# A change to a kernel

A Trainium2 kernel in Tile. Each change is traced through the code before it is run; then its result is given, and at the end why.

## The inputs

From the reference program:

~~~python
D_MODEL = 2048
BATCH = 1
SEQ = 512
DEPTH = 2
MIX_WIDTH = D_MODEL
EPS = 1e-6
BLOCK = 128
NEG = -1e30
SWA_WIDTH = MIX_WIDTH // 2
SWA_HEAD_DIM = 64
SWA_Q_HEADS = SWA_WIDTH // SWA_HEAD_DIM
SWA_KV_HEADS = 2
SWA_GROUP = SWA_Q_HEADS // SWA_KV_HEADS
WINDOW = 128
MLA_WIDTH = MIX_WIDTH - SWA_WIDTH
MLA_V_DIM = 128
MLA_HEADS = MLA_WIDTH // MLA_V_DIM
MLA_NOPE_DIM = 128
MLA_ROPE_DIM = 64
MLA_QK_DIM = MLA_NOPE_DIM + MLA_ROPE_DIM
Q_LORA_RANK = 384
KV_LORA_RANK = 256
ROPE_THETA = 10000.0
A_Q = SWA_Q_HEADS * SWA_HEAD_DIM
A_KV = SWA_KV_HEADS * SWA_HEAD_DIM
A_GATE = SWA_WIDTH
B_GATE = MLA_WIDTH
IN_WIDTH = A_Q + 2 * A_KV + A_GATE + Q_LORA_RANK + KV_LORA_RANK + MLA_ROPE_DIM + B_GATE
DEPTH_2 = 1
N_META = 16
SB_HEADS = 8
SB_HEAD_DIM = D_MODEL // 16
SB_WIDTH = SB_HEADS * SB_HEAD_DIM
POOL_WINDOWS = (2, 4, 8, 16)
POOL_GROUPS = len(POOL_WINDOWS)
POOL_WIDTH = D_MODEL // 2
POOL_GROUP_DIM = POOL_WIDTH // POOL_GROUPS
Q_BLOCK = 128
RMS_EPS = 1e-6
def setup_inputs(seed=0):
    out = dict(first_inputs(seed))
    for name, value in second_inputs(seed + 1).items():
        if name != "x":
            out[name + "_2"] = value
    return out
def setup_inputs(seed=0):
    import zlib
    import numpy as np
    out = dict(_drawn_inputs(seed))
    spreads = {}
    factors = {'attn_norm_g': 6.916,
     'swa_sinks': 3.745,
     'q_a_norm_g': 8.0,
     'kv_a_norm_g': 8.0,
     'meta_tokens_2': 4.388,
     'norm_gain_2': 5.622,
     'final_gain_2': 2.845}
    for name, (base, spread) in spreads.items():
        noise = np.random.default_rng([zlib.crc32(name.encode()), seed]).standard_normal(out[name].shape)
        drawn = base * np.exp(spread * noise) if base else spread * noise
        out[name] = __import__('jax').numpy.asarray(drawn.astype(out[name].dtype))
    for name, factor in factors.items():
        out[name] = (out[name] * factor).astype(out[name].dtype)
    return out
~~~

## The kernel

This version passes the check below. Parts that the changes do not touch are left out, as marked.

~~~python
import math
from collections import deque
from contextlib import ExitStack
import numpy as np
import concourse.bass as bass
import concourse.tile as tile
from concourse import mybir
from concourse.masks import make_identity
from concourse._compat import with_exitstack
F32 = mybir.dt.float32
F32R = mybir.dt.float32r
AF = mybir.ActivationFunctionType
ALU = mybir.AluOpType
AX = mybir.AxisListType
P = 128
S = 512
NB = S // P
DM = 2048
NC = DM // P
DEPTH = 2
EPS = 1e-6
NEG = -1e30
NM = 16
W = S + NM
HW_ = W // 2
NPAIR = 8
NHEAD = 8
SB = 8
MLA_SCALE = 192.0 ** -0.5
SB_SCALE = 128.0 ** -0.5
SLOPES = [2.0 ** (-8.0 * (h + 1) / 16.0) for h in range(16)]
POOL_W = (2, 4, 8, 16)
GRP = 3
NSLOT = 76
M2 = NM // 2
GPLAIN = 4
EARLYT = 4
HEADS = {("ga", 0): 0, ("ga", 1): 1, ("ga", 3): 2, ("ga", 5): 3, ("ga", 6): 4, ("pu", 0): 5, ("pu", 3): 6, ("pu", 5): 7}
HN = S // 2
NPLAIN = 4
NSPILL = 8
SUMPAIRS = 39
NSIDE = 3
TP_WAIT = 4000
def _order1():
    seq = [("cq", 0), ("cq", 1), ("cq", 2), ("ckv", 0), ("ckv", 1), ("kr", 0)]
    for p in range(4):
        seq += [("pa", p), ("gb", 2 * p), ("pb", p), ("pc", p), ("gb", 2 * p + 1)]
    seq += [("ka", 0), ("va", 0), ("qa", 0)]
    for i in range(1, NPAIR):
        seq += [("qa", i), ("ga", i - 1)]
    return seq + [("ga", NPAIR - 1)]
def _order2():
    seq = [("gp", i) for i in range(8)]
    for g in range(4):
        seq += [("u", 2 * g), ("u", 2 * g + 1), ("pw", g)]
    for kind, n in (("k", SB), ("q", SB), ("v", SB), ("ma", NC), ("mp", NC), ("ga", SB), ("pu", NC), ("au", NC)):
        seq += [(kind, i) for i in range(n)]
    return seq
def _plain(kind, i):
    return kind == "ga" or kind == "gp" and i < GPLAIN
SEQ1 = _order1()
SEQ2 = _order2()
WCOLS = 1024
V_ATTN_G = 0
V_QA_G = V_ATTN_G + DEPTH * NC
V_KV_G = V_QA_G + DEPTH * 3
V_FIN1 = V_KV_G + DEPTH * 2
V_NORM2 = V_FIN1 + NC
V_PSC = V_NORM2 + NC
V_FIN2 = V_PSC + 8
V_SINK = V_FIN2 + NC
V_N = V_SINK + DEPTH * 16
C_COS = 0
C_SIN = C_COS + S
C_DELTA = C_SIN + S
C_DIAG = C_DELTA + 256
C_MASKB = C_DIAG + S
C_NTRI = C_MASKB + S
C_NTRIM = C_NTRI + P
C_NONE = C_NTRIM + P
C_WIN = C_NONE + P
C_ROWM = C_WIN + 240
C_N = C_ROWM + 8
@with_exitstack
def trunk_kernel(ctx, tc, xT, w_in, w_qkv, w_out, w_in2, w_pool, w_aup, w_pup, w_out2, metaT, vec, cst, outT):
    nc = tc.nc
    const = ctx.enter_context(tc.tile_pool(name="const", bufs=1))
    slots = ctx.enter_context(tc.tile_pool(name="slots", bufs=NSLOT))
    wp = ctx.enter_context(tc.tile_pool(name="wp", bufs=3))
    small = ctx.enter_context(tc.tile_pool(name="small", bufs=4))
    psum = ctx.enter_context(tc.tile_pool(name="psum", bufs=1, space=bass.MemoryType.PSUM))
    nc.scalar.preload_act_table_set("natural_log_exp_and_others")
    def slot(name, dt=F32, cols=S):
        t = slots.tile([P, W], dt, tag="s", name=name)
        return t[:, :cols]
    def ps_mm(name, cols=S):
        return psum.tile([P, S], F32, tag="mm", name=name, bufs=4)[:, :cols]
    def ps_at(name, cols=S):
        return psum.tile([P, S], F32, tag="at", name=name, bufs=4)[:, :cols]
    def f32(t):
        return t.bitcast(F32)
    def tt(out, a, b, op):
        nc.vector.tensor_tensor(out, a, b, op)
    def stt(out, a, s, b, op0, op1):
        nc.vector.scalar_tensor_tensor(out, a, s, b, op0, op1)
    def act(out, x, func, bias=0.0, scale=1.0, accum_out=None):
        if accum_out is None:
            nc.scalar.activation(out, x, func, bias=bias, scale=scale)
        else:
            nc.scalar.activation(out, x, func, bias=bias, scale=scale, accum_out=accum_out)
    def halves(t):
        return t.rearrange("p (h c) -> p h c", h=2)
    def real(t):
        return halves(t)[:, :, M2:]
    def split(src, name, cols=S, hi=None, lo=None):
        if hi is None:
            hi = slot(name + "h", F32R, cols)
            lo = slot(name + "l", F32R, cols)
        nc.scalar.copy(hi, src)
        tt(lo, src, f32(hi), ALU.subtract)
        return hi, lo
    clock = [0.0]
    def mm(out, a, b, start, stop, passes=1):
        clock[0] += passes * max(b.free_size() / 2.4, 53.0) + 3.0
        last_pe[0] = nc.tensor.matmul(out, a, b, start=start, stop=stop, skip_group_check=True).ins
    def transp(out, x):
        clock[0] += 110.0
        nc.tensor.transpose(out, x, ident)
    def mm3(out, ah, al, bh, bl, start, stop):
        mm(out, ah, bh, start, False)
        mm(out, ah, bl, False, False)
        mm(out, al, bh, False, stop)
    def mm2(out, a, bh, bl, start, stop):
        mm(out, a, bh, start, False)
        mm(out, a, bl, False, stop)
    vecs = const.tile([P, V_N], F32, name="vecs")
    nc.scalar.dma_start(vecs, vec)
    ident = const.tile([P, P], F32, name="ident")
    make_identity(nc, ident)
    ones = const.tile([P, P], F32, name="ones")
    nc.vector.memset(ones, 1.0)
    ones_r = const.tile([P, P], F32R, name="ones_r")
    nc.vector.tensor_copy(ones_r, ones)
    def vcol(i):
        return vecs[:, i:i + 1]
    wq = deque()
    wready = deque()
    def w_raw(src, n, tag="wr", bufs=3):
        raw = wp.tile([P, WCOLS], F32, tag=tag, name=tag, bufs=bufs)[:, :n]
        nc.sync.dma_start(raw, src)
        return raw
    def load_w_dma():
        src, n = wq.popleft()
        return w_raw(src, n), n
    wsd = tc.dram_tile([SUMPAIRS, 2, P, WCOLS + 16], F32, name="wsd")[:, :, :, :WCOLS]
    presum = deque()
    last_pe = [None, 0]
    def plan_sums(pairs):
        assert len(pairs) <= SUMPAIRS
        for p in range(0, len(pairs), 2):
            ops = []
            for k in range(p, min(p + 2, len(pairs))):
                a11, a12, a21, a22 = pairs[k]
                ops += [(wsd[k, 0], a21, 0), (wsd[k, 1], a21, 0)]
            for k in range(p, min(p + 2, len(pairs))):
                a11, a12, a21, a22 = pairs[k]
                ops += [(wsd[k, 0], a22, 1), (wsd[k, 1], a11, 1)]
            presum.extend(ops)
    def sum_step():
        dst, src, add = presum.popleft()
        kw = {"accum_op": ALU.add} if add else {}
        i = nc.gpsimd.dma_start(dst, src, **kw)
        tc.add_manual_dep(i.ins, last_pe[0].name, mybir.DependencyInfo(
            mybir.DependencyClass.Sync, mybir.DependencyReason.DATA), reason="pace")
    def pair_steps(p, a11, a12, a21, a22, n):
        st = {}
        def raw(name, src, **kw):
            st[name] = w_raw(src, n, **kw)
            return st[name]
        def plus(name):
            tt(st["s"], st["s"], st[name], ALU.add)
            return st["s"]
        make = [lambda: raw("s", wsd[p, 0], tag="ws", bufs=2), lambda: raw("a11", a11), lambda: plus("a11"),
                lambda: raw("a12", a12), lambda: raw("s3", wsd[p, 1]), lambda: plus("a12"), lambda: raw("a22", a22)]
        return [(f, n) for f in make]
    def load_w_split(raw, n):
        hi = wp.tile([P, WCOLS], F32R, tag="wh", name="wh")[:, :n]
        lo = wp.tile([P, WCOLS], F32R, tag="wl", name="wl")[:, :n]
        nc.scalar.copy(hi, raw)
        tt(lo, raw, f32(hi), ALU.subtract)
        wready.append((hi, lo))
    def next_w():
        while len(wready) < 2 and wq:
            if callable(wq[0][0]):
                make, n = wq.popleft()
                load_w_split(make(), n)
            else:
                load_w_split(*load_w_dma())
            last_pe[1] += 1
            if last_pe[1] > 12 and last_pe[1] % 3 and presum:
                sum_step()
        return wready.popleft()
    def gemm(nt, nu, nk, rhs, wide=False, cols=S):
        if wide:
            ps = [ps_mm("mmA", HW_), ps_mm("mmB", HW_)]
            cuts = [slice(0, HW_), slice(HW_, W)]
        else:
            ps = [ps_mm("mm", cols) for _ in range(nt)]
            cuts = None
        n = nu * nk
        for u in range(nu):
            for t in range(nt):
                wh, wl = next_w()
                for h in range(2 if wide else 1):
                    for k in range(nk):
                        c = u * nk + k
                        bh, bl = rhs(c)
                        if wide:
                            bh, bl = bh[:, cuts[h]], bl[:, cuts[h]]
                        out = ps[h if wide else t]
                        if not wide and bh.shape[1] == W:
                            bh, bl, out = real(bh), real(bl), halves(out)
                        sl = slice(k * P, (k + 1) * P)
                        mm3(out, wh[:, sl], wl[:, sl], bh, bl, c == 0, c == n - 1)
                        yield
        return ps
    side = []
    def start_side(g, delay=0.0):
        side.append([g, clock[0] + delay])
    def step(e):
        try:
            e[1] = clock[0] + (next(e[0]) or 0.0)
        except StopIteration:
            side.remove(e)
    def tick():
        for e in side[:NSIDE]:
            if e[1] <= clock[0]:
                step(e)
    def need(ready):
        while not ready():
            e = min(side[:NSIDE], key=lambda e: e[1])
            clock[0] = max(clock[0], e[1])
            step(e)
    def run_gemm(nu, nk, rhs, wide=False, group=1, n=S):
        g = gemm(group, nu, nk, rhs, wide, n)
        while True:
            try:
                next(g)
            except StopIteration as e:
                return e.value if wide or group > 1 else e.value[0]
            tick()
    def t_set(a, b):
        w = a[0].shape[1]
        n = w // 2
        lo, hi = slice(0, n), slice(n, w)
        ra, rb = slot("ra", F32, w), slot("rb", F32, w)
        nc.gpsimd.tensor_tensor(ra, f32(a[0]), f32(a[1]), ALU.add)
        nc.gpsimd.tensor_tensor(rb, f32(b[0]), f32(b[1]), ALU.add)
        t12, t34 = slot("t12", F32, w), slot("t34", F32, w)
        tt(t12[:, lo], ra[:, lo], ra[:, hi], ALU.subtract)
        tt(t34[:, lo], ra[:, hi], rb[:, hi], ALU.subtract)
        tt(t12[:, hi], rb[:, hi], t12[:, lo], ALU.add)
        tt(t34[:, hi], rb[:, lo], t12[:, hi], ALU.subtract)
        p12, p34 = split(t12, "t12", w), split(t34, "t34", w)
        def cut(p, sl):
            return p[0][:, sl], p[1][:, sl]
        return {"t1": cut(p12, lo), "t2": cut(p12, hi), "t3": cut(p34, lo), "t4": cut(p34, hi),
                "b11": cut(a, lo), "b21": cut(b, lo), "b22": cut(b, hi)}
    def run_pair(ts, nk, skip=0):
        n = ts[0]["t1"][0].shape[1] - skip
        z, x, y = ps_mm("z", n), ps_mm("x", n), ps_mm("y", n)
        def prod(ps, key, first, last):
            wh, wl = next_w()
            for k in range(nk):
                sl = slice(k * P, (k + 1) * P)
                bh, bl = ts[k][key]
                mm3(ps, wh[:, sl], wl[:, sl], bh[:, skip:], bl[:, skip:], first and k == 0, last and k == nk - 1)
                tick()
        prod(z, "t1", True, True)
# ... lines 281 to 288 left out
        tt(a, m1, y, ALU.subtract)
        prod(x, "b21", False, True)
        prod(y, "t3", False, True)
        tt(b, y, m1, ALU.subtract)
        prod(z, "b22", False, True)
        prod(y, "t4", False, True)
        return x, (a, z), (y, m1), (b, m5)
    def pair_out(c, sc):
        w = sc.shape[1]
        n = w // 2
        t0, t1 = slot("c0", F32, w), slot("c1", F32, w)
        tt(t0[:, :n], c[0], sc[:, :n], ALU.mult)
        tt(t1[:, n:], c[3][0], c[3][1], ALU.subtract)
        tt(t0[:, n:], c[1][0], c[1][1], ALU.add)
        tt(t0[:, n:], t0[:, n:], sc[:, n:], ALU.mult)
        tt(t1[:, :n], c[2][0], c[2][1], ALU.subtract)
        tt(t1, t1, sc, ALU.mult)
        return t0, t1
    def rsqrt_m(out, m, n):
        t = slot("rs_t", F32, n)
        act(t, m, AF.Ln)
        act(out, t, AF.Exp, scale=-0.5)
        stt(t, out, -0.5, out, ALU.mult, ALU.mult)
        tt(t, t, m, ALU.mult)
        stt(out, t, 1.5, out, ALU.add, ALU.mult)
    def rsqrt_of(out, msum, inv_d, n):
        m = slot("rs_m", F32, n)
        nc.vector.tensor_scalar(m, msum, inv_d, EPS, op0=ALU.mult, op1=ALU.add)
        rsqrt_m(out, m, n)
    def colsum(parts, n=S):
        ah, al = parts
        ps = ps_at("csum", n)
        mm2(ps, ones_r, ah, al, True, True)
        return ps
    class SumSq:
        def __init__(self, name, cols=S):
            self.acc = None
            self.name = name
            self.cols = cols
        def add(self, x, n=None):
            q = slot(self.name + "q", F32, self.cols)
            act(q, x, AF.Square)
            if self.acc is None:
                self.acc = q
            else:
                nc.gpsimd.tensor_tensor(self.acc, self.acc, q, ALU.add)
    def gate_sigmoid(g, name):
        a = slot(name + "a")
        act(a, g, AF.Abs)
        act(a, a, AF.Exp, scale=-1.0)
        act(a, a, AF.Ln, bias=1.0)
        stt(a, g, 0.0, a, ALU.min, ALU.subtract)
        act(a, a, AF.Exp)
        return a
    def gate_silu(ps, r, name):
        g = slot(name + "g")
        tt(g, ps, r, ALU.mult)
        return silu(g, name)
    def silu(g, name):
        a = gate_sigmoid(g, name)
        nc.gpsimd.tensor_tensor(g, g, a, ALU.mult)
        return g
    cos_t = slot("cos_t")
# ... lines 352 to 354 left out
    ident_r = const.tile([P, P], F32R, name="ident_r")
    nc.vector.tensor_copy(ident_r, ident)
    def load_consts1():
        nc.sync.dma_start(cos_t, cst[:, C_COS:C_COS + S])
        nc.sync.dma_start(sin_t, cst[:, C_SIN:C_SIN + S])
        nc.sync.dma_start(delta_t, cst[:, C_DELTA:C_DELTA + 256])
        nc.sync.dma_start(diag_t, cst[:, C_DIAG:C_DIAG + S])
    xd = [tc.dram_tile([P, NC, S], F32, name=f"xd{i}") for i in range(2)]
    def split_g(x, g, name):
        hi = slot(name + "h", F32R)
        lo = slot(name + "l", F32R)
        nc.scalar.mul(hi, x, g)
        stt(lo, x, g, f32(hi), ALU.mult, ALU.subtract)
        return hi, lo
    def swa_prep(kf, vf, res):
        kz = []
        for kv in range(2):
# ... lines 372 to 378 left out
            kz.append((h, l))
        yield 2500
        tp = ps_at("vtp")
        for b in range(NB):
# ... lines 383 to 392 left out
    def swa_pair(i, qps, r, st, nsink, gate, ydst):
# ... lines 394 to 403 left out
        for kv in range(2):
            nc.gpsimd.tensor_scalar(al[:, kv * 256:(kv + 1) * 256], delta_t, -SLOPES[kv * 8 + i], None, op0=ALU.mult)
        yield 4500
        while "vz" not in st:
            yield 500
        kz, vz = st["kz"], st["vz"]
        nm = small.tile([P, 8], F32, tag="nm", name="nm")
        rs = small.tile([P, 8], F32, tag="rs", name="rs")
        es = small.tile([P, 8], F32, tag="es", name="es")
        pts = []
        for b in range(NB):
# ... lines 415 to 429 left out
            pts.append(pt)
            yield 1200
        sk = nsink[:, 2 * i:2 * i + 2].unsqueeze(1).to_broadcast([P, NB, 2])
        tt(es.rearrange("p (b k) -> p b k", k=2), nm.rearrange("p (b k) -> p b k", k=2), sk, ALU.subtract)
# ... lines 434 to 436 left out
        for b in range(NB):
            c0 = P if b == 0 else 0
            v = pts[b].rearrange("p (h k) -> p h k", k=256)[:, :, c0:256]
            nc.vector.tensor_tensor(v, v, rs[:, 2 * b:2 * b + 2].unsqueeze(2).to_broadcast([P, 2, 256 - c0]), ALU.mult)
        yield 4000
        o = [ps_at("o"), ps_at("o")]
        todo = []
        def pv(j, nq, th, tl, first):
            for kv in range(2):
                cs = slice(kv * nq * P, (kv + 1) * nq * P)
                mm2(o[kv][:, j * P:(j + nq) * P], vz[kv][:, j, :], th[:, cs], tl[:, cs], first, j == 3)
        for j in (0, 2, 1, 3):
# ... lines 449 to 452 left out
            for kv in range(2):
                for a in range(nq):
                    src = pts[j + a][:, kv * 256 + (1 - a) * P:kv * 256 + (2 - a) * P]
                    transp(tp[:, (kv * nq + a) * P:(kv * nq + a + 1) * P], src)
            n = 2 * nq * P
            split(tp[:, :n], "", hi=th[:, :n], lo=tl[:, :n])
            if todo:
                pv(*todo.pop())
            todo.append((j, nq, th, tl, j == 0))
            yield TP_WAIT
        pv(*todo.pop())
        while ("a", i) not in gate:
            yield 500
        y = slot("ya")
        for kv in range(2):
# ... lines 468 to 470 left out
            tt(y[on], o[kv][on], y[on], ALU.add)
        nc.gpsimd.tensor_tensor(y, y, gate.pop(("a", i)), ALU.mult)
        ydst[8 + i] = y
    def lora_norm(pss, gcol, name, res):
# ... lines 475 to 477 left out
        parts = split(sq.acc, "cs")
        yield 6000
        cs = colsum(parts)
        rc = slot(name + "r")
# ... lines 482 to 487 left out
    def rope_of(ps, name):
        a = slot(name + "a")
        b = slot(name + "b")
        tt(a, ps, cos_t, ALU.mult)
        for q in range(4):
            src = slice(32 * q, 32 * q + 32)
            d = 32 * (q ^ 1)
            tt(b[d:d + 32], ps[src], sin_t[src], ALU.mult)
        nc.gpsimd.tensor_tensor(a, a, b, ALU.add)
        return a
    def mla_proj_a(cqn, ckvn, res):
        wh, wl = next_w()
# ... lines 500 to 511 left out
        wh, wl = next_w()
# ... lines 513 to 529 left out
        wh, wl = next_w()
# ... lines 531 to 541 left out
    def mla_head(h, pr, kr, gate, ydst):
# ... lines 543 to 547 left out
        nm = small.tile([P, 4], F32, tag="nm4", name="nm4")
        rs = small.tile([P, 4], F32, tag="rs4", name="rs4")
        pts = []
        for i in range(NB):
            n = (i + 1) * P
            sc = ps_at("msc")
            qs = slice(i * P, n)
            mm3(sc[:, :n], qh[:, qs], ql[:, qs], kh[:, :n], kl[:, :n], True, False)
            mm2(sc[:, :n], qr[:, qs], krh[:, :n], krl[:, :n], False, True)
            p = slot("mp")
            nc.vector.tensor_tensor_reduce(p[:, :n], sc[:, :n], diag_t[:, S - n:], -MLA_SCALE, 1e38, ALU.add, ALU.min,
                                           nm[:, i:i + 1])
# ... lines 560 to 562 left out
            pts.append(p)
            yield 1200
        yield 2500
        o = ps_at("mo")
        todo = []
        def pv(js, offs, th, tl):
            for j in js:
                vh, vl = pr["v", j // 2]
                vs = slice((j % 2) * 256 + hh * P, (j % 2) * 256 + hh * P + P)
                cs = slice(offs[j], offs[j] + (NB - j) * P)
                mm3(o[:, j * P:], vh[:, vs], vl[:, vs], th[:, cs], tl[:, cs], j == 0, j == 2)
        for js in ((0,), (1, 3), (2,)):
# ... lines 575 to 585 left out
            if todo:
                pv(*todo.pop())
            todo.append((js, offs, th, tl))
            yield TP_WAIT
        pv(*todo.pop())
        while ("b", h) not in gate:
            yield 500
        y = slot("yb")
        tt(y, o, gate.pop(("b", h)), ALU.mult)
        ydst[h] = y
    def grouped(w, t0, n):
        for u in range(2):
            for t in range(t0, t0 + n):
                wq.append((w[t, u], WCOLS))
    def plan():
# ... lines 601 to 623 left out
        for kind, i in SEQ2:
            if kind == "pw":
                wq.append((w_pool[i], 512))
            elif kind == "au":
                wq.append((w_aup[i], WCOLS))
            elif kind == "pu":
                wq.append((w_pup[i], WCOLS))
            elif not _plain(kind, i):
# ... lines 632 to 654 left out
    def load_consts2():
        for name, src, n in (("maskB", C_MASKB, S), ("tri", C_NTRI, 2 * P), ("none", C_NONE, P), ("nwin", C_WIN, 240)):
            raw = slot("craw", F32, n)
            nc.gpsimd.dma_start(raw, cst[:, src:src + n])
            k2[name] = slot(name, F32R, n)
            nc.gpsimd.tensor_copy(k2[name], raw)
        for name in ("zwh", "zwl"):
            k2[name] = slot(name, F32R, 480)
            nc.gpsimd.memset(f32(k2[name]), 0.0)
        nc.gpsimd.dma_start(rowm, cst[:, C_ROWM:C_ROWM + 8])
    rowm = small.tile([P, 8], F32, tag="rowm", name="rowm", bufs=1)
    def layer(lay, h, rd, x_src, x_dst):
        nsink = small.tile([P, 16], F32, tag="nsink", name="nsink", bufs=2)
        nc.vector.tensor_scalar(nsink, vecs[:, V_SINK + 16 * lay:V_SINK + 16 * lay + 16], -1.0, None, op0=ALU.mult)
        hget = lambda c: h[c]
        def scaled(name, ps=None):
            if ps is None:
                ps = run_gemm(2, 8, hget)
            t = slot(name)
            tt(t, ps, rd["r"], ALU.mult)
            return t
        y = [None] * NC
        ys = [None] * NC
        def yget(c):
            if ys[c] is None:
                need(lambda: y[c] is not None)
                ys[c] = split(y[c], f"y{c}")
                y[c] = None
            return ys[c]
# ... lines 684 to 688 left out
        for kind, i in SEQ1:
            if kind == "cq":
                if i == 0:
                    pss = run_gemm(2, 8, hget, group=GRP)
                    need(lambda: "r" in rd)
                    start_side(lora_norm([scaled("cq", ps) for ps in pss], V_QA_G + 3 * lay, "cqn", st))
# ... lines 695 to 700 left out
            elif kind == "gb":
                gate["b", i] = gate_silu(run_gemm(2, 8, hget), rd["r"], "gb")
            elif kind == "pa":
                need(lambda: "cqn" in st and "ckvn" in st)
                proj[i] = {}
                mla_proj_a(st["cqn"], st["ckvn"], proj[i])
# ... lines 707 to 710 left out
            elif kind == "pc":
                pr = proj.pop(i)
                mla_proj_c(st["ckvn"], pr)
                for hh in range(2):
# ... lines 715 to 719 left out
            elif kind == "qa":
                yget(i)
                start_side(swa_pair(i, run_gemm(2, 8, hget), rd["r"], st, nsink, gate, y))
            elif kind == "ga":
                gate["a", i] = gate_silu(run_gemm(2, 8, hget), rd["r"], "ga")
        sq = SumSq("x")
        if lay == 1:
            sq2 = SumSq("xg")
        res = []
        for j in range(NC):
            xo = slot("xo")
            nc.sync.dma_start(xo, x_src[:, j, :])
            if j == 0:
                first = run_gemm(2, 8, yget, group=GRP)
            ps = first[j] if j < GRP else run_gemm(2, 8, yget)
            xn = slot("xn")
            tt(xn, ps, xo, ALU.add)
            nc.sync.dma_start(x_dst[:, j, :], xn)
            sq.add(xn)
            if lay == 0:
# ... lines 740 to 754 left out
        def scales():
            parts = split(sq.acc, "cs")
            yield 6000
            r1 = slot("r", F32, S)
            if lay == 0:
# ... lines 760 to 764 left out
            cs1 = colsum(parts)
            yield 1500
            cs2 = colsum(parts2)
            m = slot("m2")
            nc.vector.tensor_scalar(m, cs1, EPS / DM, EPS * EPS, op0=ALU.mult, op1=ALU.add)
            stt(m, cs2, 1.0 / DM, m, ALU.mult, ALU.add)
            sr = slot("sr")
            rsqrt_m(sr, m, S)
            sm = slot("sm", F32, NM)
            rsqrt_of(sm, colsum(partsm, NM), 1.0 / DM, NM)
            s = slot("sc2", F32, W)
            nc.scalar.copy(real(s), halves(sr))
            nc.scalar.copy(halves(s)[:, :, :M2], halves(sm))
            rn["s"], rn["sr"] = s, sr
            rsqrt_of(r1, cs1, 1.0 / DM, S)
            rn["r"] = r1
        start_side(scales())
        return res, rn
    sq0 = SumSq("x0")
    h = []
    xs = []
    with tc.manual_schedule(engines={mybir.EngineType.Activation, mybir.EngineType.DVE, mybir.EngineType.SP}):
        def x_load(c):
            xs.append(slot("xs"))
            nc.sync.dma_start(xs[c], xT[:, c, :])
        def x_use(c):
            h.append(split_g(xs[c], vcol(V_ATTN_G + c), "h"))
        x_load(0)
        raw0 = load_w_dma()
        for c in range(1, 8):
            x_load(c)
        raw1 = load_w_dma()
        for c in range(8, 12):
            x_load(c)
        raw2 = load_w_dma()
        for c in range(12, NC):
            x_load(c)
        load_consts1()
        x_use(0)
        load_w_split(*raw0)
        for c in range(1, 4):
            x_use(c)
            sq0.add(xs[c - 1])
        for c in range(4, 8):
            x_use(c)
            sq0.add(xs[c - 1])
        load_w_split(*raw1)
        for c in range(8, 12):
            x_use(c)
            sq0.add(xs[c - 1])
        load_w_split(*raw2)
        for c in range(12, NC):
            x_use(c)
            sq0.add(xs[c - 1])
        sq0.add(xs[NC - 1])
    xs = None
    rd = {}
    def scale0():
        parts = split(sq0.acc, "cs")
        yield 23000
        r = slot("r")
        rsqrt_of(r, colsum(parts), 1.0 / DM, S)
        rd["r"] = r
    start_side(scale0())
    h, rd = layer(0, h, rd, xT, xd[0])
    metas = slot("metas", F32, NM * NC)
    nc.sync.dma_start(metas, metaT)
    mq = slot("mq", F32, NM * NC)
    act(mq, metas, AF.Square)
    metasq = slot("metasq", F32, NM)
    nc.vector.tensor_reduce(metasq, mq.rearrange("p (c t) -> p t c", t=NM), AX.X, ALU.add)
    X2, rd = layer(1, h, rd, xd[0], xd[1])
    h = None
    VM = slot("VM", F32, P)
    zM = slot("zM")
    RM = slot("RM")
    def softplus(z, name):
        t = slot(name, F32, z.shape[1])
        act(t, z, AF.Abs)
        act(t, t, AF.Exp, scale=-1.0)
        act(t, t, AF.Ln, bias=1.0)
        stt(t, z, 0.0, t, ALU.max, ALU.add)
        return t
    WHERE = {0: (0, 0), 1: (1, 0), 3: (1, 384), 2: (2, 0)}
    def sb_head(hd):
        raw = {}
        for kind, n in (("k", W), ("q", S), ("v", W)):
            raw[kind] = slot(kind + "r", F32, n)
            nc.gpsimd.dma_start(raw[kind], qkvd[kind][:, hd, :])
        yield 6000
        kh, kl = split(raw["k"], "k", W)
        qh, ql = slot("qh", F32R), slot("ql", F32R)
        nc.scalar.mul(qh, raw["q"], SB_SCALE)
        stt(ql, raw["q"], SB_SCALE, f32(qh), ALU.mult, ALU.subtract)
        vf = raw["v"]
        nc.gpsimd.tensor_copy(halves(VM[:, hd * NM:(hd + 1) * NM]), halves(vf)[:, :, :M2])
        raw = None
        yield 1500
        vh, vl = v_split(vf)
        yield 600
        zb = [ps_at("zA"), ps_at("zB"), ps_at("zC", 256)]
        def region(j, frm=None):
            frm = j if frm is None else frm
            bk, c0 = WHERE[j]
            return bk, slice(c0 + (frm - j) * P, c0 + (NB - j) * P)
        def ks(j):
            return slice(token(j), token(j) + P)
        mm3(zb[0], kh[:, ks(0)], kl[:, ks(0)], qh, ql, True, False)
        mm(zb[0][:, :P], ident_r, maskB[:, :P], False, True)
        mm3(zb[2], kh[:, ks(2)], kl[:, ks(2)], qh[:, 256:], ql[:, 256:], True, False)
        mm(zb[2][:, :P], ident_r, maskB[:, :P], False, True)
        mm(zb[1], ident_r, maskB, True, False)
        mm3(zb[1][:, :384], kh[:, ks(1)], kl[:, ks(1)], qh[:, 128:], ql[:, 128:], False, False)
        mm3(zb[1][:, 384:], kh[:, ks(3)], kl[:, ks(3)], qh[:, 384:], ql[:, 384:], False, True)
        spf = [softplus(z, "sp") for z in zb]
        spt = [split(t, "sp", t.shape[1]) for t in spf]
        suf = {}
        below = spf[1][:, 384:]
        for j in (2, 1, 0):
            n = (NB - j) * P
            bk, sl = region(j)
            t = slot("suf", F32, n)
            nc.gpsimd.tensor_tensor(t[:, P:], spf[bk][:, sl][:, P:], below, ALU.add)
            nc.gpsimd.tensor_copy(t[:, :P], spf[bk][:, sl][:, :P])
            below = t
            suf[j] = split(t, "suf", n)
        suf[3] = tuple(t[:, 384:] for t in spt[1])
        yield 2500
        zo = (hd % 2) * 240 + 112
        nc.vector.tensor_copy(halves(zwh[:, zo:zo + NM]), halves(f32(kh))[:, :, :M2])
        nc.vector.tensor_copy(halves(zwl[:, zo:zo + NM]), halves(f32(kl))[:, :, :M2])
        win = slice(zo - NM * hd, zo - NM * hd + P)
        pm = ps_at("zm")
        mm3(pm, zwh[:, win], zwl[:, win], qh, ql, True, True)
        if hd == 0:
            nc.scalar.copy(zM, pm)
        else:
            tt(zM, pm, zM, ALU.add)
        yield 6000
        def sp(j, frm=None):
            bk, sl = region(j, frm)
            return spt[bk][0][:, sl], spt[bk][1][:, sl]
        for j in range(NB):
            bk, sl = region(j)
            mm2(zb[bk][:, sl], tri[:, :P], *sp(j), False, True)
            if j < NB - 1:
                n = (NB - 1 - j) * P
                bk, sl = region(j, j + 1)
                mm2(zb[bk][:, sl], none, suf[j + 1][0][:, :n], suf[j + 1][1][:, :n], False, True)
        yield 1000
        pm = ps_at("rm")
        mm2(pm, nwin[:, 112 - NM * hd:240 - NM * hd], *suf[0], True, True)
        if hd == 0:
            nc.scalar.copy(RM, pm)
        else:
            tt(RM, pm, RM, ALU.add)
        At = []
        for z in zb:
            a = slot("A", F32, z.shape[1])
            act(a, z, AF.Exp)
            At.append(split(a, "A", z.shape[1]))
        yield 7000
        o = ps_at("so")
        for j in (0, 1, 2, 3):
            bk, sl = region(j)
            vs = slice(j * P, (j + 1) * P)
            mm3(o[:, j * P:], vh[:, vs], vl[:, vs], At[bk][0][:, sl], At[bk][1][:, sl], j == 0, j == 3)
        orw = slot("oraw")
        nc.scalar.copy(orw, o)
        o_raw[hd] = orw
    def token(j):
        return M2 + j * P + (M2 if j >= NB // 2 else 0)
    def v_split(vf):
        tp = ps_at("vt")
        for j in range(NB):
            transp(tp[:, j * P:(j + 1) * P], vf[:, token(j):token(j) + P])
        return split(tp, "v")
    o_raw = {}
    gates = {}
    oa = [None] * SB
    od = tc.dram_tile([P, 8, S], F32, name="od")
    gpd = tc.dram_tile([P, 8, S], F32, name="gpd")
    ypd = tc.dram_tile([P, NC, S], F32, name="ypd")
    sgd = tc.dram_tile([P, 2 * NC, S], F32, name="sgd")
    qkvd = {k: tc.dram_tile([P, SB, n], F32, name=k + "d") for k, n in (("k", W), ("q", S), ("v", W))}
    def meta_final():
        while len(o_raw) < SB:
            yield 500
        sp = split(softplus(zM, "spm"), "spm")
        yield 4000
        pm = ps_at("lm")
        mm2(pm, tri[:, P:], *sp, True, True)
        L = slot("Lm")
        nc.gpsimd.tensor_tensor(L, zM, RM, ALU.add)
        tt(L, pm, L, ALU.add)
        act(L, L, AF.Exp)
        Ah, Al = split(L, "Am")
        pv = ps_at("vmt", P)
        transp(pv, VM)
        vm = slot("vm", F32, P)
        nc.scalar.copy(vm, pv)
        vmh, vml = split(vm, "vm", P)
        yield 5000
        for hd in range(SB):
            mh = small.tile([P, 2 * P], F32R, tag="mh", name="mh", bufs=2)
            nc.vector.tensor_scalar(mh[:, :P], f32(vmh), rowm[:, hd:hd + 1], None, op0=ALU.mult)
            nc.vector.tensor_scalar(mh[:, P:], f32(vml), rowm[:, hd:hd + 1], None, op0=ALU.mult)
            ps = ps_at("om")
            mm3(ps, mh[:, :P], mh[:, P:], Ah, Al, True, True)
            t = o_raw.pop(hd)
            tt(t, ps, t, ALU.add)
            tt(t, t, gates.pop(("a", hd)), ALU.mult)
            oa[hd] = split(t, f"oa{hd}")
            yield 3000
    def pool_sums(uf, w):
        cur = uf
        n = 1
        lo_c = 0
        while n < w:
            lo_c += n
            t = slot("pl", F32, W)
            nc.gpsimd.tensor_tensor(t[:, lo_c:], cur[:, lo_c:], cur[:, lo_c - n:W - n], ALU.add)
            cur = t
            n *= 2
        d = slot("pd")
        stt(d, cur[:, NM:], 1.0 / w, uf[:, NM:], ALU.mult, ALU.subtract)
        return split(d, "pd")
    x2 = lambda c: X2[c]
    pooled = {}
    tset = []
    op = [None] * 8
    mg = {}
    def load(src, name, n=S):
        t = slot(name, F32, n)
        nc.gpsimd.dma_start(t, src)
        return t
    def t_build(get, upto):
        while len(tset) < upto:
            n = len(tset)
            tset.append(t_set(get(n), get(n + 8)))
            yield 5000
    def u_order(t):
        u = slot("uf", F32, W)
        nc.scalar.copy(halves(u[:, NM:]), real(t))
        nc.scalar.copy(halves(u[:, :NM]), halves(t)[:, :, :M2])
        return u
    def o_load(c):
        op[c] = split(load(od[:, c, :], "ol"), f"o{c}")
    start_side(t_build(x2, 8))
    for kind, i in SEQ2:
        if (kind, i) in HEADS:
            if kind == "ga" and i == 0:
                load_consts2()
                maskB, tri, none, nwin, zwh, zwl = (k2[n] for n in ("maskB", "tri", "none", "nwin", "zwh", "zwl"))
            start_side(sb_head(HEADS[kind, i]))
            if HEADS[kind, i] == SB - 1:
                start_side(meta_final())
        if kind == "pw":
            wh, wl = next_w()
            rhs = [pooled.pop(2 * i), pooled.pop(2 * i + 1)]
            for d in range(2):
                gp = load(gpd[:, 2 * i + d, :], "gpl")
                ps = ps_mm("pw")
                for k in range(2):
                    sl = slice(d * 256 + k * P, d * 256 + (k + 1) * P)
                    mm3(ps, wh[:, sl], wl[:, sl], *rhs[k], k == 0, k == 1)
                t = slot("mix")
                stt(t, ps, vcol(V_PSC + 2 * i + d), gp, ALU.mult, ALU.mult)
                nc.gpsimd.dma_start(od[:, 2 * i + d, :], t)
        elif kind == "pu":
            gp = load(sgd[:, NC + i, :], "sgl")
            yp = slot("yp")
            tt(yp, run_gemm(1, 8, lambda c: op[c]), gp, ALU.mult)
            nc.gpsimd.dma_start(ypd[:, i, :], yp)
        elif kind == "au":
            if i == 0:
                op = None
                need(lambda: all(t is not None for t in oa))
                tset = []
            ga = load(sgd[:, i, :], "sgl")
            yp = load(ypd[:, i, :], "ypl")
            ya = slot("ym")
            tt(ya, run_gemm(1, 8, lambda c: oa[c]), ga, ALU.mult)
            nc.gpsimd.tensor_tensor(ya, ya, yp, ALU.add)
            mg[i] = split(ya, f"mg{i}")
            if 8 <= i < 8 + EARLYT:
                tset.append(t_set(mg[i - 8], mg[i]))
        elif kind == "gp" and i < GPLAIN:
            ps = run_gemm(2, 8, x2)
            need(lambda: "s" in rd)
            sp, sr = rd["s"], rd["sr"]
            nc.gpsimd.dma_start(gpd[:, i, :], gate_silu(ps, sr, "gp"))
        elif kind == "ga":
            if i == 0:
                tset = None
            gates["a", i] = gate_silu(run_gemm(2, 8, x2), sr, "ga")
            if i == SB - 1:
                X2 = None
                for c in range(8):
                    o_load(c)
        elif i % 2 == 0:
            need(lambda: len(tset) == 8)
            w = kind in ("k", "u", "v")
            c = pair_out(run_pair(tset, 8, 0 if w else M2), sp if w else sr)
            for d, t in enumerate(c):
                if kind == "u":
                    pooled[i + d] = pool_sums(u_order(t), POOL_W[i // 2])
                elif kind == "gp":
                    nc.gpsimd.dma_start(gpd[:, i + d, :], silu(t, "gp"))
                elif kind in qkvd:
                    nc.gpsimd.dma_start(qkvd[kind][:, i + d, :], t)
                else:
                    at = i + d + (0 if kind == "ma" else NC)
                    nc.scalar.dma_start(sgd[:, at, :], gate_sigmoid(t, "sg"))
    oa = None
    mget = lambda c: mg[c]
    acc = None
    hss = []
    def hs_load(j):
        hs = slot("hs")
        nc.sync.dma_start(hs, xd[1][:, j, :])
        stt(hs, hs, vcol(V_FIN1 + j), rd["r"], ALU.mult, ALU.mult)
        hss.append(hs)
    hsd = tc.dram_tile([P, NSPILL, S], F32, name="hsd")
    def square_gain(j, hs, n):
        q = slot("oq", F32, n)
        act(q, hs, AF.Square)
        nc.scalar.mul(hs, hs, vcol(V_FIN2 + j))
        return q
    def finish(j, ps, sl, n):
        hs = hss[j][:, sl]
        tt(hs, ps, hs, ALU.add)
        return square_gain(j, hs, n)
    def tile_done(j, q):
        if acc is not None:
            nc.gpsimd.tensor_tensor(acc, acc, q, ALU.add)
        if j < NSPILL:
            nc.gpsimd.dma_start(hsd[:, j, :], hss[j])
            hss[j] = None
        return q if acc is None else acc
    start_side(t_build(mget, 8))
    full = slice(0, S)
    lo, hi = slice(0, HN), slice(HN, S)
    for j in range(NPLAIN):
        hs_load(j)
        if j == 0:
            first = run_gemm(2, 8, mget, group=GRP)
        q = finish(j, first[j] if j < GRP else run_gemm(2, 8, mget), full, S)
        acc = tile_done(j, q)
    need(lambda: len(tset) == 8)
# ... lines 1115 to 1129 left out
    for j in range(NSPILL):
        hss[j] = slot("hs")
        nc.sync.dma_start(hss[j], hsd[:, j, :])
    hs_load(NC - 2)
    hs_load(NC - 1)
    HS = HN
    def scale_out(sl, qs):
        yield 2500
        cs = ps_at("csum", HS)
        for n, q in enumerate([acc[:, sl]] + qs):
# ... lines 1140 to 1142 left out
        for j in range(0, NC, 2):
            o = slot("out")
            for d in range(2):
                t = hss[j + d][:, sl]
                eng = nc.gpsimd if (j + d) % 3 == 1 else nc.vector
                eng.tensor_tensor(o[:, d * HS:(d + 1) * HS], t, r3, ALU.mult)
            nc.sync.dma_start(outT[:, j:j + 2, sl], o.rearrange("p (d n) -> p d n", d=2))
    for hf in range(2):
        sl = slice(hf * HS, (hf + 1) * HS)
        qs = [finish(j, run_gemm(2, 8, lambda c: (mg[c][0][:, sl], mg[c][1][:, sl]), n=HS), sl, HS)
              for j in (NC - 2, NC - 1)]
        start_side(scale_out(sl, qs))
    need(lambda: not side)
def _consts():
# ... lines 1157 to 1161 left out
    c[:, C_COS:C_COS + S] = np.tile(cos, (4, 1))
# ... lines 1163 to 1178 left out
def _tiles(w, rows=None):
    K, M = w.shape
    nk = min(K // P, 8)
    a = w.reshape(K // (nk * P), nk, P, M // P, P).transpose(3, 0, 2, 1, 4)
    return a.reshape(M // P, K // (nk * P), P, nk * P)
def _cols(v):
    return np.asarray(v).reshape(-1, P).T
_PAIR = np.concatenate([np.r_[i * 64:(i + 1) * 64, (i + 8) * 64:(i + 9) * 64] for i in range(NPAIR)])
def _in_cols():
    base = dict(zip(("qa", "ka", "va", "ga", "cq", "ckv", "kr", "gb"), np.cumsum([0, 1024, 128, 128, 1024, 384, 256, 64])))
    cols = []
    for kind, i in SEQ1:
        if kind in ("qa", "ga"):
            cols.append(base[kind] + _PAIR[i * P:(i + 1) * P])
        elif kind == "kr":
            cols.append(base[kind] + np.arange(P) % 64)
        elif kind in base:
            cols.append(base[kind] + i * P + np.arange(P))
    return np.concatenate(cols)
def _in2_cols():
    base = dict(zip(("q", "k", "v", "ga", "u", "gp", "ma", "mp"),
                    np.cumsum([0, 1024, 1024, 1024, 1024, 1024, 1024, 2048])))
    return np.concatenate([base[kind] + i * P + np.arange(P) for kind, i in SEQ2 if kind in base])
def _qkv_pack(wq, wkv):
    def kc(w):
        return w.reshape(-1, P, w.shape[1]).transpose(1, 0, 2).reshape(P, -1)
    out = []
    for p in range(4):
        h0, h1 = 2 * p, 2 * p + 1
        qn = [kc(wq[:, h * 192:h * 192 + 128]) for h in (h0, h1)]
        kn = [kc(wkv[:, h * 256:h * 256 + 128]) for h in (h0, h1)]
        qr = kc(np.concatenate([wq[:, h * 192 + 128:(h + 1) * 192] for h in (h0, h1)], 1))
        v = kc(np.concatenate([wkv[:, h * 256 + 128:(h + 1) * 256] for h in (h0, h1)], 1))
        out.append(np.concatenate([qn[0], qn[1], kn[0], qr, kn[1], v], 1))
    return np.stack(out)
def kernel(**inputs):
# ... lines 1215 to 1235 left out
    }
    nc = bacc.Bacc("TRN2", target_bir_lowering=False, num_devices=1)
    arrays, args = {}, []
    for name, v in host.items():
        v = np.ascontiguousarray(v)
        arrays[f"in_{name}"] = v
        args.append(nc.dram_tensor(f"in_{name}", v.shape, F32, kind="ExternalInput").ap())
    out = nc.dram_tensor("out_0", (P, NC, S), F32, kind="ExternalOutput").ap()
# ... lines 1244 to 1249 left out
~~~

## The check

Each version is built for the chip and then run in the instruction-level simulator with its race detector on. The run must end, and the outputs must be finite and agree with the reference within bounds. A version can fail by a data race, a semaphore race, a deadlock, NaN or inf, wrong values, a read of memory that it has not written, or a refusal by the build. The simulator fills memory that was never written with NaN and refuses most reads of bytes that still belong to an earlier tile. Tile gives a tile its slot at its first write; tiles of one tag take their slots in the order in which the code first writes them, while other ready work may be reordered; a deadlock over slots is found when the kernel is built.

## Change 1, to the kernel above

~~~diff
--- before.py
+++ after.py
@@ -33,13 +33,13 @@
 GRP = 3
 NSLOT = 76
 M2 = NM // 2
-GPLAIN = 4
+GPLAIN = 6
 EARLYT = 4
 HEADS = {("ga", 0): 0, ("ga", 1): 1, ("ga", 3): 2, ("ga", 5): 3, ("ga", 6): 4, ("pu", 0): 5, ("pu", 3): 6, ("pu", 5): 7}
 HN = S // 2
 NPLAIN = 4
 NSPILL = 8
-SUMPAIRS = 39
+SUMPAIRS = 38
 NSIDE = 3
 TP_WAIT = 4000
 def _order1():
@@ -53,8 +53,8 @@
 def _order2():
     seq = [("gp", i) for i in range(8)]
     for g in range(4):
-        seq += [("u", 2 * g), ("u", 2 * g + 1), ("pw", g)]
-    for kind, n in (("k", SB), ("q", SB), ("v", SB), ("ma", NC), ("mp", NC), ("ga", SB), ("pu", NC), ("au", NC)):
+        seq += [("u", 2 * g), ("u", 2 * g + 1), ("k", 2 * g), ("k", 2 * g + 1), ("pw", g)]
+    for kind, n in (("q", SB), ("v", SB), ("ma", NC), ("mp", NC), ("ga", SB), ("pu", NC), ("au", NC)):
         seq += [(kind, i) for i in range(n)]
     return seq
 def _plain(kind, i):
@@ -805,7 +805,7 @@
         for c in range(1, 4):
             x_use(c)
             sq0.add(xs[c - 1])
-        for c in range(4, 8):
+        for c in range(8):
             x_use(c)
             sq0.add(xs[c - 1])
         load_w_split(*raw1)
@@ -850,8 +850,8 @@
         raw = {}
         for kind, n in (("k", W), ("q", S), ("v", W)):
             raw[kind] = slot(kind + "r", F32, n)
-            nc.gpsimd.dma_start(raw[kind], qkvd[kind][:, hd, :])
-        yield 6000
+            nc.sync.dma_start(raw[kind], qkvd[kind][:, hd, :])
+        yield 9000
         kh, kl = split(raw["k"], "k", W)
         qh, ql = slot("qh", F32R), slot("ql", F32R)
         nc.scalar.mul(qh, raw["q"], SB_SCALE)
@@ -859,9 +859,9 @@
         vf = raw["v"]
         nc.gpsimd.tensor_copy(halves(VM[:, hd * NM:(hd + 1) * NM]), halves(vf)[:, :, :M2])
         raw = None
-        yield 1500
+        yield 3000
         vh, vl = v_split(vf)
-        yield 600
+        yield 1200
         zb = [ps_at("zA"), ps_at("zB"), ps_at("zC", 256)]
         def region(j, frm=None):
             frm = j if frm is None else frm
@@ -889,7 +889,7 @@
             below = t
             suf[j] = split(t, "suf", n)
         suf[3] = tuple(t[:, 384:] for t in spt[1])
-        yield 2500
+        yield 4500
         zo = (hd % 2) * 240 + 112
         nc.vector.tensor_copy(halves(zwh[:, zo:zo + NM]), halves(f32(kh))[:, :, :M2])
         nc.vector.tensor_copy(halves(zwl[:, zo:zo + NM]), halves(f32(kl))[:, :, :M2])
@@ -900,7 +900,7 @@
             nc.scalar.copy(zM, pm)
         else:
             tt(zM, pm, zM, ALU.add)
-        yield 6000
+        yield 8000
         def sp(j, frm=None):
             bk, sl = region(j, frm)
             return spt[bk][0][:, sl], spt[bk][1][:, sl]
@@ -923,7 +923,7 @@
             a = slot("A", F32, z.shape[1])
             act(a, z, AF.Exp)
             At.append(split(a, "A", z.shape[1]))
-        yield 7000
+        yield 8000
         o = ps_at("so")
         for j in (0, 1, 2, 3):
             bk, sl = region(j)
@@ -996,13 +996,13 @@
     mg = {}
     def load(src, name, n=S):
         t = slot(name, F32, n)
-        nc.gpsimd.dma_start(t, src)
+        nc.sync.dma_start(t, src)
         return t
     def t_build(get, upto):
         while len(tset) < upto:
             n = len(tset)
             tset.append(t_set(get(n), get(n + 8)))
-            yield 5000
+            yield 7000
     def u_order(t):
         u = slot("uf", F32, W)
         nc.scalar.copy(halves(u[:, NM:]), real(t))
@@ -1010,7 +1010,7 @@
         return u
     def o_load(c):
         op[c] = split(load(od[:, c, :], "ol"), f"o{c}")
-    start_side(t_build(x2, 8))
+    start_side(t_build(x2, 8), 9000)
     for kind, i in SEQ2:
         if (kind, i) in HEADS:
             if kind == "ga" and i == 0:
@@ -1057,6 +1057,9 @@
         elif kind == "ga":
             if i == 0:
                 tset = None
+            if False:
+                o_load(2 * (i - SB + 2))
+                o_load(2 * (i - SB + 2) + 1)
             gates["a", i] = gate_silu(run_gemm(2, 8, x2), sr, "ga")
             if i == SB - 1:
                 X2 = None
~~~

### Trace

1. The hunks, in order.
 - `GPLAIN` 4→6 and `SUMPAIRS` 39→38: which `gp` tiles are plain, and the size of `wsd` in DRAM.
 - `_order2`: the eight `k` entries move in between the `u` and `pw` entries of each group.
 - Prologue: `for c in range(4, 8)` becomes `for c in range(8)`. It touches list `h`, `sq0`, `xs` and slots of tag "s".
 - `sb_head`: three loads go from `nc.gpsimd` to `nc.sync`, and its yields grow.
 - `load`: `nc.gpsimd` to `nc.sync`. `t_build`: yield 5000→7000, first start delayed by 9000.
 - `if False:` guards two `o_load` calls.

2. Does `SUMPAIRS = 38` still hold the pairs? Before, the paired entries of SEQ2 were gp 4..7 (2), u 4, k 4, q 4, v 4, ma 8, mp 8, which makes 34. The last GEMM has NC = 16 tiles, less `NPLAIN` = 4, less the two written as `(NC - 2, NC - 1)`: 10 tiles, 5 pairs. The sum is 39, the old constant. With `GPLAIN = 6` only gp 6,7 remain paired, one pair fewer, hence 38, and `assert len(pairs) <= SUMPAIRS` is met. The lines of `plan` that build the list are partly left out, but this count agrees with both constants.

3. Do the gp branches agree with the new split? gp 0..5 meet `kind == "gp" and i < GPLAIN` and run `run_gemm(2, 8, x2)`. gp 6 falls to `elif i % 2 == 0` and runs `run_pair`. gp 7 matches no branch, being the second half of that pair, which `gpd[:, i + d, :]` writes with i = 6, d = 1. All eight rows of `gpd` are written, and `_plain` uses the same constant for the weights.

4. Does the reordering of `k` break an index? `_in2_cols` walks SEQ2, so the host columns follow the new order; the main loop and the printed part of `plan` walk SEQ2 as well. For g = 0 the order is u0, u1, k0, k1, pw0. u0 fills `pooled[0]` and `pooled[1]`, k0 writes `qkvd["k"]` rows 0 and 1, and pw0 pops `pooled[0]` and `pooled[1]`. For g = 3, k6 writes rows 6 and 7. All k rows precede ga 0, where the first `sb_head` starts. The two pooled pairs merely stay live through one more pair. The remaining lines of `plan` are left out, so its indexing cannot be followed further.

5. The prologue, by hand. The x_load calls come first: c = 0, then 1..7, 8..11, 12..15, so `xs` has 16 entries before any `x_use`. Then:
 - `x_use(0)`: h[0] = block 0.
 - `range(1, 4)`: h[1..3] = blocks 1..3; sq0 takes xs[0], xs[1], xs[2].
 - `range(8)`, c = 0: `h.append(split_g(xs[0], ...))` puts block 0 into h[4]; `xs[c - 1]` is `xs[-1]`, that is xs[15].
 - c = 1..3: h[5..7] = blocks 1..3; sq0 takes xs[0..2] a second time.
 - c = 4..7: h[8..11] = blocks 4..7; sq0 takes xs[3..6].
 - `range(8, 12)`: h[12..15] = blocks 8..11.
 - `range(12, 16)`: h[16..19] = blocks 12..15, then xs[15] again.

6. Is the read of `xs[-1]` one of unwritten bytes? Its DMA `nc.sync.dma_start(xs[c], xT[:, c, :])` with c = 15 is earlier in the code, and Tile adds the wait for it. That is a legal, finite read of the wrong block.

7. Who consumes `h`? `hget = lambda c: h[c]`, and `run_gemm(2, 8, hget)` goes over c = u * 8 + k, 0..15. The weight chunk for c is still block c of the K rows: `_tiles` reshapes by K in order. At c = 4 weight rows 512..639 meet x rows 0..127. At c = 15 rows 1920..2047 meet x block 11. Blocks 12..15 never enter a layer 0 projection, and twelve of sixteen chunks are mispaired. No printed line reindexes `h` or removes entries.

8. Does anything cancel this? `sq0` now counts blocks 0, 1, 2 and 15 twice, so `rd["r"]` comes from 20 block sums with `1.0 / DM`; it is too small by roughly sqrt(16/20). A scale cannot repair mispaired blocks in any case. Queries, latent vectors, keys, values and gates of layer 0 are all wrong. Although `cq` and `ckv` are normalised again, that normalises wrong vectors. The residual adds `xo` straight from xT, so the output keeps a correct part, but the attention branch, with its gain factors of about 7 and 8, differs at order one.

9. Could the build stop first on slots? The prologue holds at most 16 xs, 40 split tiles, a few constants and one or two squares: about 62 of `NSLOT` = 76. Afterwards h[16..19] have no reader beyond their own split (`stt` reads `f32(hi)`), so a release that depends on all accessors frees these 8 at once. Were they held by the Python list instead, layer 0 would lose 8 slots, and a deadlock could appear. Against that, the output phase makes new parts while the caller's `h` still refers to the old ones: 32 old, 32 of `ys` and 32 new would exceed 76 already, as far as the printed lines of `layer` go. Release by last access fits better. Lines of `layer` are left out, so some risk stays.

10. The loads moved to SP. `qkvd`, `gpd`, `od`, `sgd` and `ypd` are Tile DRAM tiles, so a read after a write made on another queue gets its completion wait. The Trainium skill's DMA page says that two DMAs are ordered only by the completion semaphore, not by a queue; Tile tracks this dependency, and neither a cast nor an accumulate is asked of the SP queue (all F32). `sum_step` with its `accum_op` stays on GpSimd.

11. Yields and delays alter only the trace order of side work. `need(lambda: len(tset) == 8)` still drives `t_build` before the first pair at gp 6, and `need` advances `clock[0]` past the delay. `if False:` emits nothing.

12. Weighing: the repeated blocks in `h` are certain on every schedule and give finite wrong projections. The slot deadlock is only possible, and the accessor rule speaks against it. The forecast is a kernel that builds and runs to its end, and then differs from the reference.

Verdict before the run: it gives wrong values (chance of passing: 2 in 100).

### Result

The version deadlocked.

~~~text
DeadlockException: Deadlock detected!
Tile ws_24388 (needed by I-24389, InstDMACopy from kernel.py::151) is waiting for a slot of tag 'ws' (without tag= or offset=, a tile's tag is its name) of pool 'wp' (bufs=2); all of that tag's slots are held by ws_23919, ws_24148.
Tile wh_20853 (needed by I-20855, InstTensorCopy from kernel.py::190) is waiting for a slot of tag 'wh' (without tag= or offset=, a tile's tag is its name) of pool 'wp' (bufs=3); all of that tag's slots are held by wh_20558, wh_20623, wh_20762.
Tile wr_21063 (needed by I-21064, InstDMACopy from kernel.py::151) is waiting for a slot of tag 'wr' (without tag= or offset=, a tile's tag is its name) of pool 'wp' (bufs=3); all of that tag's slots are held by wr_20851, wr_20887, wr_20951.
Tile zC_20635 (needed by I-20640, InstMatmult from kernel.py::126) is waiting for a slot of tag 'at' of pool 'psum' (bufs=4); all of that tag's slots are held by zA_20484, zA_20633, zB_20485, zC_20486.
If the tiles on a line above must be live at the same time, raise bufs= for their tag or give some of them another tag.
  line 1247, in kernel: with tile.TileContext(nc) as tc, tc.manual_schedule(engines={mybir.EngineType.PE}):
~~~

## Trying a fix

`zC_20635` needs a fifth `at` slot: `zA_20484`, `zB_20485`, `zC_20486` of one head and `zA_20633` of the next hold all four. Likely heads 0 and 1, one `ga` GEMM apart: 48 matmuls, about 10400 clock. Even without matmul time, the first head's z tiles wait 4500 + 8000 + 1000 = 13500 before `act(a, z, AF.Exp)`. The next head's matmuls thus precede, in the fixed PE order, the matmuls that lead to that release. The `wh`, `wr` and `ws` lines are weights stalled behind PE. Cutting only this window is not enough: the yields before z (9000, 3000, 1200) also keep the first head's matmul time out of the gap. All `sb_head` yields need the old pace. Separately, trace step 5's repeated blocks need `range(4, 8)`.

~~~diff
--- before.py
+++ after.py
@@ -806,5 +806,5 @@
             x_use(c)
             sq0.add(xs[c - 1])
-        for c in range(8):
+        for c in range(4, 8):
             x_use(c)
             sq0.add(xs[c - 1])
@@ -852,5 +852,5 @@
             raw[kind] = slot(kind + "r", F32, n)
             nc.sync.dma_start(raw[kind], qkvd[kind][:, hd, :])
-        yield 9000
+        yield 6000
         kh, kl = split(raw["k"], "k", W)
         qh, ql = slot("qh", F32R), slot("ql", F32R)
@@ -860,7 +860,7 @@
         nc.gpsimd.tensor_copy(halves(VM[:, hd * NM:(hd + 1) * NM]), halves(vf)[:, :, :M2])
         raw = None
-        yield 3000
+        yield 1500
         vh, vl = v_split(vf)
-        yield 1200
+        yield 600
         zb = [ps_at("zA"), ps_at("zB"), ps_at("zC", 256)]
         def region(j, frm=None):
@@ -890,5 +890,5 @@
             suf[j] = split(t, "suf", n)
         suf[3] = tuple(t[:, 384:] for t in spt[1])
-        yield 4500
+        yield 2500
         zo = (hd % 2) * 240 + 112
         nc.vector.tensor_copy(halves(zwh[:, zo:zo + NM]), halves(f32(kh))[:, :, :M2])
@@ -901,5 +901,5 @@
         else:
             tt(zM, pm, zM, ALU.add)
-        yield 8000
+        yield 6000
         def sp(j, frm=None):
             bk, sl = region(j, frm)
@@ -924,5 +924,5 @@
             act(a, z, AF.Exp)
             At.append(split(a, "A", z.shape[1]))
-        yield 8000
+        yield 7000
         o = ps_at("so")
         for j in (0, 1, 2, 3):
~~~

The head steps regain the interleaving of the passing kernel, including the close pairs at `ga` 0/1, `ga` 5/6 and `pu` 3/5, so each z set should be released in time. Restored prologue blocks give `h` sixteen entries again. The reordered `k`, `GPLAIN = 6`, SP loads and the slower `t_build` stay. The failed build reached the heads without reporting a wait for tag `s`, which favours the earlier slot totals; the later `t_build` and the left-out weight plan remain the main risks. Chance of passing: 82 in 100.

The patched version passed the check.

The run confirms the patch, not each hunk alone; it was not run on a chip. It cures the deadlock, giving up the longer `sb_head` yields. "All `sb_head` yields need the old pace" is false: the last follows `act(a, z, AF.Exp)`. "Cutting only this window is not enough" is unsupported: with only the 4500 and the first 8000 put back, head 0's `tri` would come near 21,700, ahead of head 1's z near 23,580. That reckoning covers heads 0 and 1 only, and no run tried it. `range(4, 8)` mends the repeated blocks, whose values no run tested.

## Why change 1 failed

PE keeps code order, so the first head's `tri`/`none` matmuls, which its `act(a, z, AF.Exp)` needs, must be traced before the next head's z matmuls. `step` reads `clock[0]` before it runs `next`, so a head's own matmuls do not delay the time at which its next step is due.

Reckoned from ga 0, ignoring tick granularity, head 0 reaches z at 13,200 and `tri` near 25,700; head 1 starts near 10,384 and reaches z near 23,580, too early. Before the change, `tri` came near 16,600 and head 1's z near 21,540, because head 0's matmuls then fell inside the `ga` 0 GEMM and put off head 1's start. The shorter yields were the protection, since `bufs=4` holds only one set of three z tiles and one transient.

The second fault has its own rule: `hget` indexes `h` by position, so `h` must hold the sixteen blocks once each, in order.

On a chip. The build stops while the instructions are being ordered, so no program exists and nothing reaches a chip.

The trace in hindsight. Step 11 went wrong: "Yields and delays alter only the trace order of side work." That order decides which PE matmuls stand ahead of others, and it was assumed harmless. Step 9 looked for a slot deadlock only in tag "s"; no step counted `ps_at`'s `bufs=4` against `zb = [ps_at("zA"), ps_at("zB"), ps_at("zC", 256)]`, three tiles held across two lengthened yields.

The printed `clock` arithmetic, run for the neighbouring entries `("ga", 0): 0, ("ga", 1): 1`, would have shown the overlap. The PE manual schedule itself appears only in the message, but `clock` and `tick` already suggest that PE order is meant.

Step 12's "builds and runs to its end" was therefore false. The repeated blocks in `h` from `range(8)` are a second fault by the code, but the build stopped first, so its wrong values were not run.

To carry over. When a change alters the yields or the start times of interleaved generators that hold pool tiles across yields, recompute on the kernel's own clock whether two instances now overlap, and count their tiles against the tag's `bufs` in PE order.
